# A change to a kernel

A Trainium2 kernel in Tile. Each change is traced through the code before it is run; then its result is given, and at the end why.

## The inputs

From the reference program:

~~~python
D_MODEL = 1024
BATCH = 1
SEQ = 1024
DEPTH = 1
N_MEM = 256
D_MIX = D_MODEL
ML_HEADS = 4
ML_DH = D_MIX // 2 // ML_HEADS
ML_W = ML_HEADS * ML_DH
ML_CHUNK = 64
CONV_W = 4
FX_HEADS = 8
FX_DH = (D_MIX - ML_W) // FX_HEADS
FX_W = FX_HEADS * FX_DH
Q_BLOCK = 128
X_HEADS = 4
X_DH = D_MODEL // X_HEADS
D_FF = 4 * D_MODEL
EPS = 1e-6
IN_SIZES = (2 * ML_W, ML_W, ML_W, ML_HEADS, ML_HEADS, FX_W, FX_W, FX_W, FX_HEADS)
IN_COLS = 4 * ML_W + 2 * ML_HEADS + 3 * FX_W + FX_HEADS
kernel_name = "hymba_mlstm_fox_hybrid"
_drawn_inputs = setup_inputs
def setup_inputs(seed: int = 0) -> dict:
    key = jax.random.key(seed)
    ks = jax.random.split(key, 24)
    f32 = jnp.float32
    def w(k, shape, fan_in):
        return jax.random.normal(k, shape, f32) * (fan_in ** -0.5)
    def gain(k, shape):
        return 1.0 + 0.1 * jax.random.normal(k, shape, f32)
    def small(k, shape):
        return 0.01 * jax.random.normal(k, shape, f32)
    return {
        "x": jax.random.normal(ks[0], (BATCH, SEQ, D_MODEL), f32),
        "mem": jax.random.normal(ks[1], (BATCH, N_MEM, D_MODEL), f32),
        "ln1": gain(ks[2], (DEPTH, D_MODEL)),
        "w_in": w(ks[3], (DEPTH, D_MODEL, IN_COLS), D_MODEL),
        "ml_conv_w": w(ks[4], (DEPTH, CONV_W, 2 * ML_W), CONV_W),
        "ml_conv_b": small(ks[5], (DEPTH, 2 * ML_W)),
        "ml_b_i": small(ks[6], (DEPTH, ML_HEADS)),
        "ml_b_f": 3.0 + 0.1 * jax.random.normal(ks[7], (DEPTH, ML_HEADS), f32),
        "ml_norm": gain(ks[8], (DEPTH, ML_W)),
        "fx_b_f": 3.0 + 0.1 * jax.random.normal(ks[9], (DEPTH, FX_HEADS), f32),
        "w_out": w(ks[10], (DEPTH, D_MIX, D_MODEL), D_MIX),
        "ln_x": gain(ks[11], (DEPTH, D_MODEL)),
        "ln_mem": gain(ks[12], (DEPTH, D_MODEL)),
        "w_xq": w(ks[13], (DEPTH, D_MODEL, D_MODEL), D_MODEL),
        "w_xkv": w(ks[14], (DEPTH, D_MODEL, 2 * D_MODEL), D_MODEL),
        "w_xo": w(ks[15], (DEPTH, D_MODEL, D_MODEL), D_MODEL),
        "ln2": gain(ks[16], (DEPTH, D_MODEL)),
        "w_ff1": w(ks[17], (DEPTH, D_MODEL, D_FF), D_MODEL),
        "w_ff2": w(ks[18], (DEPTH, D_FF, D_MODEL), D_FF),
        "ln_f": gain(ks[19], (D_MODEL,)),
    }
def setup_inputs(seed=0):
    import zlib
    import numpy as np
    out = dict(_drawn_inputs(seed))
    spreads = {}
    factors = {'ml_conv_b': 8.0,
     'ml_b_i': 64.0,
     'ml_b_f': 30.192,
     'fx_b_f': 31.696,
     'ln_x': 5.23,
     'ln_mem': 3.704}
    for name, (base, spread) in spreads.items():
        noise = np.random.default_rng([zlib.crc32(name.encode()), seed]).standard_normal(out[name].shape)
        drawn = base * np.exp(spread * noise) if base else spread * noise
        out[name] = __import__('jax').numpy.asarray(drawn.astype(out[name].dtype))
    for name, factor in factors.items():
        out[name] = (out[name] * factor).astype(out[name].dtype)
    return out
~~~

## The kernel

This version passes the check below. Parts that the changes do not touch are left out, as marked.

~~~python
from contextlib import ExitStack
import numpy as np
import concourse.bass as bass
import concourse.tile as tile
from concourse import mybir
from concourse._compat import with_exitstack
F32 = mybir.dt.float32
F32R = mybir.dt.float32r
AF = mybir.ActivationFunctionType
ALU = mybir.AluOpType
PSUM = bass.MemoryType.PSUM
DRAM = bass.MemoryType.DRAM
P = 128
T = 1024
TH = 512
D = 1024
KT = D // P
NM = 256
MLH = 4
FXH = 8
FXD = 64
XH = 4
DFF = 4096
KX = 1
CA, CB = {0: (2, 2), 1: (1, 2), 2: (1, 4)}[KX]
EPS = 1e-6
BIG = 1e30
def log1p_poly(degree=11):
    n = 400
    t = np.cos(np.pi * (np.arange(n) + 0.5) / n)
    x = (t + 1) / 2
    c = np.polynomial.chebyshev.Chebyshev.fit(x, np.log1p(x) / x, degree - 1, domain=[0, 1])
    return [float(v) for v in c.convert(kind=np.polynomial.Polynomial).coef[::-1]]
@with_exitstack
def hybrid_layer(ctx: ExitStack, tc: tile.TileContext, a: dict, out: bass.AP):
    nc = tc.nc
    v, s, g = nc.vector, nc.scalar, nc.gpsimd
    pool = ctx.enter_context(tc.tile_pool(name="sb", bufs=1))
    psum = ctx.enter_context(tc.tile_pool(name="ps", bufs=1, space=PSUM))
    dram = ctx.enter_context(tc.tile_pool(name="dr", bufs=1, space=DRAM))
    count = [0]
    def name(tag):
        count[0] += 1
        return f"{tag}_{count[0]}"
    def sb(tag, shape, bufs, dt=F32):
        return pool.tile(shape, dt, tag=tag, name=name(tag), bufs=bufs)
    def act(dt=F32R):
        return sb("act", [P, 8, TH], 7, dt)
    def quarters(dt=F32):
        t = act(dt).rearrange("p (i a) b -> p i (a b)", i=4)
        return [t[:, i] for i in range(4)]
    BUFS = dict(a=1, b=2, c=2, d=2, e=2, f=2, p=2, y=1)
    def w4(shape=(P, 1024), dt=F32):
        t = sb("w4", [P, 1024], 5, dt)[: shape[0]]
        return t.rearrange("p (a b) -> p a b", b=shape[2]) if len(shape) == 3 else t
    def z4():
        return sb("z4", [P, T + 3], 2)
    def w2(tag, n=512, dt=F32, p=P):
        return sb("r_" + tag, [P, 512], BUFS[tag], dt)[:p, :n]
    def col(tag, n=1, bufs=3):
        return sb("c_" + tag, [P, 8], bufs)[:, :n]
    PBUFS = dict(sc=3, mm=1, m2=1, tp=2, ov=1)
    def ps_tile(tag):
        return psum.tile([P, 512], F32, tag=tag, name=name(tag), bufs=PBUFS[tag])
    def sc():
        return ps_tile("sc")
    def tp():
        return ps_tile("tp")
    def ov_():
        return ps_tile("ov")
    turn = [0]
    banks = ["mm", "tp", "m2", "tp"]
    def mm():
        tag = banks[turn[0] % len(banks)]
        turn[0] += 1
        return ps_tile(tag)
    def const(n, shape, dt=F32):
        return pool.tile(shape, dt, tag=n, name=n, bufs=1)
# ... lines 79 to 92 left out
    vec = const("vec", [P, a["vec"].shape[1]])
    def split(hi, lo, src, scale=None):
        if scale is None:
            s.activation(hi, src, AF.Copy)
            return v.tensor_tensor(out=lo, in0=src, in1=hi.bitcast(F32), op=ALU.subtract)
        else:
            s.activation(hi, src, AF.Copy, scale=scale)
            return v.scalar_tensor_tensor(out=lo, in0=src, scalar=scale, in1=hi.bitcast(F32), op0=ALU.mult, op1=ALU.subtract)
    aid = [v]
    spare = {}
    def rotate(*tags):
        spare[tags] = spare.get(tags, -1) + 1
        return w2(tags[spare[tags] % len(tags)])
    def weights(src, n=1024):
        return weight_parts(weight_load(src, n))
    def weight_load(src, n=1024):
        raw = sb("wr", [P, 1024], 2)[:, :n]
        load(raw, src)
        return raw
    def weight_parts(raw):
        n = raw.shape[1]
        hi = sb("wh", [P, 1024], 3, F32R)[:, :n]
        lo = sb("wl", [P, 1024], 3, F32R)[:, :n]
        parts = 2 if aid[0] is g else 1
        for i in range(parts):
            c = slice(i * n // parts, (i + 1) * n // parts)
            s.activation(hi[:, c], raw[:, c], AF.Copy)
        for i in range(parts):
            c = slice(i * n // parts, (i + 1) * n // parts)
            (v if i else aid[0]).tensor_tensor(out=lo[:, c], in0=raw[:, c], in1=hi[:, c].bitcast(F32), op=ALU.subtract)
        return hi, lo
    def mm3(ps, w, x, first, last, more=False):
        nc.tensor.matmul(ps, w[1], x[0], start=first, stop=False, skip_group_check=more)
        nc.tensor.matmul(ps, w[0], x[1], start=False, stop=False, skip_group_check=more)
        nc.tensor.matmul(ps, w[0], x[0], start=False, stop=last, skip_group_check=more)
    def both(pair, f):
        return f(pair[0]), f(pair[1])
    def rsqrt_cols(out_, sums, scale, n):
        var = col("var", n)
        v.tensor_scalar(out=var, in0=sums, scalar1=scale, scalar2=EPS, op0=ALU.mult, op1=ALU.add)
        y = col("y", n)
        g.tensor_tensor(out=y, in0=var, in1=half[:, :n], op=ALU.pow)
        t = col("t", n)
        v.tensor_tensor(out=t, in0=y, in1=y, op=ALU.mult)
        v.tensor_tensor(out=t, in0=t, in1=var, op=ALU.mult)
        v.tensor_scalar(out=t, in0=t, scalar1=-0.5, scalar2=1.5, op0=ALU.mult, op1=ALU.add)
        v.tensor_tensor(out=out_, in0=y, in1=t, op=ALU.mult)
    def spread(ps, cols, n):
        for t in range(n):
            nc.tensor.matmul(ps[:, t * P : (t + 1) * P], cols[:, t : t + 1].broadcast_to([P, P]), ident, start=True, stop=True)
    def sum_cols(ps, src, n):
        for t in range(n):
            nc.tensor.matmul(ps[:, t : t + 1], src[:, t * P : (t + 1) * P], ones, start=True, stop=True)
    def square_sum(acc, x, first, by=s, add=v):
        sq = acc if first else w2("c")[:, : x.shape[-1]]
        if by is s:
            s.activation(sq, x, AF.Square)
        else:
            by.tensor_tensor(out=sq, in0=x, in1=x, op=ALU.mult)
        if not first:
            add.tensor_tensor(out=acc, in0=sq, in1=acc, op=ALU.add)
    def rsqrt_row(acc, r, nt, parts=1, bank=None):
        bank = bank or ov_
        ps = bank()
        for t in range(nt):
            for e in range(parts):
                at = (e * nt + t) * P
                nc.tensor.matmul(ps[:, t : t + 1], acc[:, at : at + P], ones, start=e == 0, stop=e == parts - 1)
        rsqrt_cols(r, ps[:, :nt], 1.0 / D, nt)
        rb = bank()
        spread(rb, r, nt)
        return rb[:, : nt * P]
    row = const("row", [P, T])
    rcol = const("rcol", [P, 8])
    def proj(w, x, tiles, kn=KT, order=None, into=None):
        wv = both(w, lambda t: t.rearrange("p (k c) -> p k c", k=kn))
        for half, n in order or [(hf, n) for n in range(tiles) for hf in range(2)]:
            ps = mm() if into is None else into
            for k in range(kn):
                mm3(ps, both(wv, lambda t: t[:, k, n * P : (n + 1) * P]), both(x[half], lambda t: t[:, k]), k == 0, k == kn - 1)
            yield n, half, ps
    VEC = {}
    at = 0
    for n_, w_ in (("ln1", 8), ("ln_x", 8), ("ln_mem", 8), ("ln2", 8), ("ln_f", 8), ("conv_w", 32), ("conv_b", 8), ("ml_norm", 4), ("b_i", 1), ("b_f", 1)):
        VEC[n_] = at
        at += w_
    load(vec, a["vec"])
    kxd = dram.tile([XH, P, 2, 2, NM], F32, name="kxd")
    vxd = dram.tile([XH, P, 2, 2, NM], F32, name="vxd")
    hmd = dram.tile([P, 2, KT, NM], F32, name="hmd")
# ... lines 183 to 198 left out
    def mem_keys(hm, n):
        w = both(weights(a["w_xk"][n]), lambda t: t.rearrange("p (k c) -> p k c", k=KT))
        ps = mm()
        for k in range(KT):
            mm3(ps[:, :NM], both(w, lambda t: t[:, k]), (hm[:, 0, k], hm[:, 1, k]), k == 0, k == KT - 1)
        lo = w2("p", NM)
        with tc.high_priority():
            v.tensor_tensor(out=lo, in0=ps[:, :NM], in1=row_m, op=ALU.mult)
        hi = w2("p", NM, F32R)
        split(hi, lo.bitcast(F32R), lo)
        load(kxd[n // 2, :, 0, n % 2], hi.bitcast(F32))
        load(kxd[n // 2, :, 1, n % 2], lo)
    def mem_values(hm, hd):
        ws = [both(weights(a["w_xv"][hd, i]), lambda t: t.rearrange("p (k c) -> p k c", k=4)) for i in range(2)]
        for t in range(2):
            ps = mm()[:, :NM]
            for k in range(KT):
                x = (hm[:, 0, k, t * P : (t + 1) * P], hm[:, 1, k, t * P : (t + 1) * P])
                mm3(ps, x, both(ws[k // 4], lambda z: z[:, k % 4]), k == 0, k == KT - 1)
            o = w2("p", dt=F32R).rearrange("p (e c) -> p e c", e=2)
            with tc.high_priority():
                split(o[:, 0], o[:, 1], ps, rcol_m[:, t : t + 1])
            load(vxd[hd, :, :, t], o.bitcast(F32))
# ... lines 222 to 225 left out
    mlqk = dram.tile([MLH, P, 4, T], F32, name="mlqk")
    ogd = dram.tile([MLH, P, T], F32, name="ogd")
    mvd = dram.tile([MLH, P, 8, 2 * P], F32, name="mvd")
    fvd = dram.tile([FXH, P, 8, 2 * FXD], F32, name="fvd")
    fqk = dram.tile([2, 2, 4, P, T], F32, name="fqk")
    def values_sink(dst, n, dim):
        def sink(t, c, ps):
            o = rotate("b", "a", "d", "e", "f").bitcast(F32R).rearrange("p (h e c) -> p h e c", h=n, e=2)
            split(o[:, :, 0], o[:, :, 1], ps.rearrange("p (h c) -> p h c", h=n), rcol[:, t : t + 1])
            load(dst[n * c : n * c + n, :, t].rearrange("h p c -> p h c"), o.bitcast(F32).rearrange("p h e c -> p h (e c)"))
        return sink
    mv_sink = values_sink(mvd, 2, P)
    fv_sink = values_sink(fvd, 4, FXD)
    def load_x(hf, i):
        for k in range(4 * i, 4 * i + 4):
            load(xs[hf][k], a["x"][:, k, hf * TH : hf * TH + TH])
    def load_x(hf, k):
        load(xs[hf][k], a["x"][:, k, hf * TH : hf * TH + TH])
# ... lines 244 to 256 left out
    def cut_x(hf, k):
        split(h[hf][0][:, k], h[hf][1][:, k], xs[hf][k], vec[:, VEC["ln1"] + k :][:, 0:1])
    def first_values(hf, k, t):
        w = both(ws[k // 4], lambda z: z[:, k % 4 * 256 : k % 4 * 256 + 256])
        mm3(tiles[hf][t], both(h[hf], lambda z: z[:, k, t * P : (t + 1) * P]), w, k == 0, k == KT - 1)
    def factors(hf):
        s.activation(row[:, hf * TH : hf * TH + TH], rsqrt_row(accs[hf], rcol[:, 4 * hf : 4 * hf + 4], 4), AF.Copy)
    for k in range(KT):
        c = slice(k % 4 * 256, k % 4 * 256 + 256)
        s.activation(ws[k // 4][0][:, c], raws[k // 4][:, c], AF.Copy)
        (g if k % 2 == 0 and k else v).tensor_tensor(out=ws[k // 4][1][:, c], in0=raws[k // 4][:, c], in1=ws[k // 4][0][:, c].bitcast(F32), op=ALU.subtract)
        cut_x(0, k)
        square_sum(accs[0], xs[0][k], k == 0, g if k % 2 else s)
        for t in range(4):
            first_values(0, k, t)
# ... lines 272 to 285 left out
    GW = 12
# ... lines 287 to 292 left out
    for hf in range(2):
        ps = mm()
        for k in range(KT):
            for p_ in (1, 0):
                nc.tensor.matmul(ps, wg[:, k], h[hf][p_][:, k], start=k == 0 and p_ == 1, stop=k == KT - 1 and p_ == 0)
        sl = slice(hf * TH, hf * TH + TH)
        for dst, q0, b in ((ii, 0, "b_i"), (lf, 64, "b_f")):
# ... lines 300 to 304 left out
    s.activation(e, lf, AF.Abs)
    s.activation(e, e, AF.Exp, scale=-1.0)
    poly = log1p_poly()
    v.tensor_scalar(out=q, in0=e, scalar1=poly[0], scalar2=poly[1], op0=ALU.mult, op1=ALU.add)
# ... lines 309 to 324 left out
    rows = dram.tile([MLH, T], F32, name="rows")
# ... lines 326 to 328 left out
    for dst, src in ((gcol, rel), (emc, top)):
        tps = ov_()
        for j in range(8):
            nc.tensor.transpose(tps[:, j * MLH : (j + 1) * MLH], src[0:MLH, j * P : (j + 1) * P], ident[:MLH, :MLH])
        s.activation(dst.rearrange("p a b -> p (a b)"), tps[:, : 8 * MLH], AF.Copy if dst is gcol else AF.Exp, scale=1.0 if dst is gcol else -1.0)
    decay = dram.tile([2, 2, GW, T], F32, name="decay")
    cut = (w4(dt=F32R)[:GW], w4(dt=F32R)[:GW])
# ... lines 336 to 339 left out
    def token_major(w_src, sink, cs=(0, 1)):
        for c in cs:
            ws = [both(weights(w_src[c, i]), lambda t: t.rearrange("p (k c) -> p k c", k=4)) for i in range(2)]
            for t in range(8):
                hf, tt = divmod(t, 4)
                ps = mm()[:, 0:256]
                for k in range(KT):
                    x = both(h[hf], lambda z: z[:, k, tt * P : (tt + 1) * P])
                    mm3(ps, x, both(ws[k // 4], lambda z: z[:, k % 4]), k == 0, k == KT - 1)
                sink(t, c, ps)
    def conv_silu(n, dst):
# ... lines 351 to 353 left out
        for _, hf, ps in proj(w, h, 1):
# ... lines 355 to 360 left out
        t = z[:, 0:T]
        s.activation(t, y, AF.Tanh, scale=0.5)
        v.scalar_tensor_tensor(out=y, in0=t, scalar=1.0, in1=y, op0=ALU.add, op1=ALU.mult)
        hi, lo = w4(dt=F32R), w4(dt=F32R)
# ... lines 365 to 367 left out
    def fx_project(which, n):
        w = weights(a["w_in"][12 + 4 * which + n])
        for _, hf, ps in proj(w, h, 1):
            lo = w2("p")
            v.scalar_tensor_tensor(out=lo, in0=ps, scalar=1.0 if which else FXD ** -0.5, in1=row[:, hf * TH : hf * TH + TH], op0=ALU.mult, op1=ALU.mult)
            hi = w2("p", dt=F32R)
            split(hi, lo.bitcast(F32R), lo)
            load(fqk[which, 0, n, :, hf * TH : hf * TH + TH], hi.bitcast(F32))
            load(fqk[which, 1, n, :, hf * TH : hf * TH + TH], lo)
    def ml_gate(hd):
        og = w4()
        for _, hf, ps in proj(weights(a["w_in"][8 + hd]), h, 1):
            o = og[:, hf * TH : hf * TH + TH]
            v.tensor_tensor(out=o, in0=ps, in1=row[:, hf * TH : hf * TH + TH], op=ALU.mult)
            s.activation(o, o, AF.Tanh, scale=0.5)
        load(ogd[hd], og)
    token_major(a["w_mv"], mv_sink, (1,))
    token_major(a["w_fv"], fv_sink)
    mem_prepare()
    for hd in range(MLH):
        conv_silu(hd, mlqk[hd, :, 0:2])
        fx_project(0, hd)
        fx_project(1, hd)
        conv_silu(MLH + hd, mlqk[hd, :, 2:4])
        ml_gate(hd)
    mix = dram.tile([2, 2, P, KT, TH], F32, name="mix")
    class Head:
        def __init__(self, hd):
            self.hd = hd
        def load(self):
            hd = self.hd
            t = act()
            for i in range(4):
                load(t[:, 2 * i : 2 * i + 2].rearrange("p a b -> p (a b)").bitcast(F32), mlqk[hd, :, i])
            qk = [t[:, 2 * i : 2 * i + 2].rearrange("p a b -> p (a b)") for i in range(4)]
            self.q, self.k = qk[:2], qk[2:]
            mv = [sb(t, [P, 1024], 3, F32R) for t in ("wh", "wl")]
            for i in range(2):
                load(mv[i].bitcast(F32), mvd[hd, :, 4 * i : 4 * i + 4].rearrange("p t c -> p (t c)"))
            self.mv = [mv[j // 4][:, j % 4 * 256 : j % 4 * 256 + 256] for j in range(8)]
            self.dens, self.sqs = col("dens", 8), col("sqs", 8)
            self.nums = []
        def state(self):
            hd, k = self.hd, self.k
            cols = col("m", 8, 1)
            m0, self.m1, self.n, wc = (cols[:, i:j] for i, j in ((0, 1), (1, 2), (2, 3), (4, 8)))
            load(m0, rows[hd : hd + 1, TH - 1 : TH].broadcast_to([P, 1]))
            s.activation(wc, gcol[:, 0:4, hd], AF.Exp, bias=m0)
            v.tensor_scalar(out=wc, in0=wc, scalar1=float(P) ** -0.5, scalar2=None, op0=ALU.mult)
            v.tensor_scalar(out=self.m1, in0=m0, scalar1=-1.0, scalar2=None, op0=ALU.mult)
            kf = w2("c")
            g.tensor_tensor(out=kf, in0=k[0][:, :TH].bitcast(F32), in1=k[1][:, :TH].bitcast(F32), op=ALU.add)
            kt = mm()
            for j in range(4):
                nc.tensor.transpose(kt[:, j * P : (j + 1) * P], kf[:, j * P : (j + 1) * P], ident)
            kw = w2("c")
            v.tensor_tensor(
                out=kw.rearrange("p (j c) -> p j c", j=4),
                in0=kt.rearrange("p (j c) -> p j c", j=4),
                in1=wc.rearrange("p (j o) -> p j o", o=1).broadcast_to([P, 4, P]),
                op=ALU.mult,
            )
            kh, kl = w2("d", dt=F32R), w2("e", dt=F32R)
            split(kh, kl, kw)
            ps = mm()
            for j in range(4):
                for t in (kl, kh):
                    nc.tensor.matmul(ps[:, 0:256], t[:, j * P : (j + 1) * P], self.mv[j], start=j == 0 and t is kl, stop=j == 3 and t is kh)
            for j in range(4):
                nc.tensor.matmul(ps[:, 256:257], kw[:, j * P : (j + 1) * P], ones, start=j == 0, stop=j == 3, skip_group_check=True)
            c32 = w2("c", P)
            s.activation(c32, ps[:, P : 2 * P], AF.Copy)
            v.tensor_tensor(out=c32, in0=ps[:, 0:P], in1=c32, op=ALU.add)
            c2 = w2("y", 2 * P, F32R)
            self.c = c2[:, 0:P], c2[:, P:]
            v.tensor_copy(self.n, ps[:, 256:257])
            split(*self.c, c32)
        def carry(self):
            hd, q = self.hd, self.q
            e = w2("c")
            load(e, rows[hd : hd + 1, TH:].broadcast_to([P, TH]))
            s.activation(e, e, AF.Exp, bias=self.m1)
            ps = mm()
            mm3(ps, self.c, both(q, lambda t: t[:, TH:]), True, True)
            num, den = w2("f"), w2("b")
            v.tensor_tensor(out=num, in0=ps, in1=e, op=ALU.mult)
            g.tensor_tensor(out=den, in0=q[0][:, TH:].bitcast(F32), in1=q[1][:, TH:].bitcast(F32), op=ALU.add)
            v.scalar_tensor_tensor(out=den, in0=den, scalar=self.n, in1=e, op0=ALU.mult, op1=ALU.mult)
            self.num1, self.den1 = num, den
        def half(self, hf):
            hd, q, k = self.hd, self.q, self.k
            nmb = w2("a")
            load(nmb, rows[hd : hd + 1, hf * TH : hf * TH + TH].broadcast_to([P, TH]))
            num = ps_tile("mm")
            acc = self.den1 if hf else w2("b")
            last = 4 * hf + 3
            for j in range(4 * hf, last + 1):
                d0 = j - 4 * hf
                c0 = min(d0 * P, 256)
                sp = ps_tile("m2")
                ks = both(k, lambda z: z[:, j * P : (j + 1) * P])
                mm3(sp[:, c0:], ks, both(q, lambda z: z[:, hf * TH + c0 : hf * TH + TH]), True, True)
                wt = acc if j == 0 else w2("c")
                s.activation(wt[:, c0:], nmb[:, c0:], AF.Exp, bias=gcol[:, j, hd : hd + 1])
                n_ = d0 * P + P - c0
                g.affine_select(out=wt[:, c0 : c0 + n_], in_=wt[:, c0 : c0 + n_], pattern=[[1, n_]], compare_op=ALU.is_ge, fill=0.0, base=c0 - d0 * P, channel_multiplier=-1)
                v.scalar_tensor_tensor(out=wt[:, c0:], in0=sp[:, c0:], scalar=float(P) ** -0.5, in1=wt[:, c0:], op0=ALU.mult, op1=ALU.mult)
                wh, wl = w2("d", dt=F32R), w2("e", dt=F32R)
                split(wh[:, c0:], wl[:, c0:], wt[:, c0:])
                if j:
                    g.tensor_tensor(out=acc[:, c0:], in0=wt[:, c0:], in1=acc[:, c0:], op=ALU.add)
                vj = self.mv[j]
                mm3(num[:, c0:], (vj[:, :P], vj[:, P:]), (wh[:, c0:], wl[:, c0:]), d0 == 0, j == last)
                yield
            sq = w2("c")
            if hf:
                nsb = self.num1
                v.tensor_tensor(out=nsb, in0=num, in1=nsb, op=ALU.add)
                s.activation(sq, nsb, AF.Square)
            else:
                nsb = w2("f")
                s.activation(nsb, num, AF.Copy)
                s.activation(sq, num, AF.Square)
            ps = ps_tile("m2")
            sum_cols(ps[:, 0:4], acc, 4)
            sum_cols(ps[:, 4:8], sq, 4)
            s.activation(self.dens[:, 4 * hf : 4 * hf + 4], ps[:, 0:4], AF.Abs)
            v.tensor_copy(self.sqs[:, 4 * hf : 4 * hf + 4], ps[:, 4:8])
            self.nums.append(nsb)
        def close(self):
            hd, dens, sqs, fac = self.hd, self.dens, self.sqs, col("fac", 8)
            og = w4()
            load(og, ogd[hd])
            v.tensor_tensor(out=dens, in0=dens, in1=emc[:, :, hd], op=ALU.max)
            rd = col("rd", 8)
            v.reciprocal(rd, dens)
            v.tensor_tensor(out=sqs, in0=sqs, in1=rd, op=ALU.mult)
            v.tensor_tensor(out=sqs, in0=sqs, in1=rd, op=ALU.mult)
            rsqrt_cols(fac, sqs, 1.0 / P, 8)
            v.tensor_tensor(out=fac, in0=fac, in1=rd, op=ALU.mult)
            for hf in range(2):
                fb = mm()
                spread(fb, fac[:, 4 * hf : 4 * hf + 4], 4)
                y = self.nums[hf]
                v.scalar_tensor_tensor(out=y, in0=y, scalar=vec[:, VEC["ml_norm"] + hd : VEC["ml_norm"] + hd + 1], in1=fb, op0=ALU.mult, op1=ALU.mult)
                v.scalar_tensor_tensor(out=y, in0=og[:, hf * TH : hf * TH + TH], scalar=1.0, in1=y, op0=ALU.add, op1=ALU.mult)
                yh, yl = w2("y", dt=F32R), y.bitcast(F32R)
                split(yh, yl, y, 0.5)
                load(mix[hf, 0, :, hd], yh.bitcast(F32))
                load(mix[hf, 1, :, hd], yl.bitcast(F32))
    stacks = []
    for _ in range(2):
        t = act().rearrange("p a b -> p (a b)").rearrange("p (i c) -> p i c", i=4)
        g.memset(t[0:FXD, 2:4].bitcast(F32), 0.0)
        g.memset(t[32:34, 2].bitcast(F32), 1.0)
        g.memset(t[0:2, 3].bitcast(F32), 1.0)
        stacks.append(t)
    def fx_load(hd):
        n, e = divmod(hd, 2)
        hs = stacks[hd % 2]
        rng = slice(e * FXD, e * FXD + FXD)
        lo_, up = slice(0, FXD), slice(FXD, P)
        for rows_, i, which, part in ((lo_, 0, 0, 0), (up, 0, 0, 1), (lo_, 1, 1, 0), (up, 1, 1, 0), (up, 2, 0, 0), (up, 3, 1, 1)):
            load(hs[rows_, i].bitcast(F32), fqk[which, part, n, rng, :])
        for at_, i, sign in ((0, 2, 0), (32, 3, 1)):
            load(hs[at_ : at_ + 2, i].bitcast(F32), decay[sign, :, MLH + hd, :])
    fvs = {}
    def fv_load(hd):
        fvs[hd] = w4((P, 8, P), F32R)
        load(fvs[hd].bitcast(F32), fvd[hd])
    def fx_scores(hd, hf):
        pt = act(F32).rearrange("p a b -> p (a b)").rearrange("p (i c) -> p i c", i=4)
        return pt, fx_score_tiles(hd, hf, pt)
    def fx_score_tiles(hd, hf, pt):
        qs, kh, qs2, kl = (stacks[hd % 2][:, i] for i in range(4))
        for d in range(4):
            i = 4 * hf + d
            wid = (i + 1) * P
            it = slice(i * P, (i + 1) * P)
            mxs, dens, fac = col("mx", 2), col("den", 2), col("rden", 2)
            parts = [(c0, min(c0 + 512, wid)) for c0 in range(0, wid, 512)]
            for e, (c0, c1) in enumerate(parts):
                sp = sc()
                c2 = max(c1, c0 + 256)
                nc.tensor.matmul(sp[:, : c2 - c0], qs2[:, it], kl[:, c0:c2], start=True, stop=False)
                nc.tensor.matmul(sp[:, : c2 - c0], qs[:, it], kh[:, c0:c2], start=False, stop=c1 < wid)
                if c1 == wid:
                    nc.tensor.matmul(sp[:, c1 - c0 - P : c1 - c0], identb, causal, start=False, stop=True)
                v.tensor_reduce(out=mxs[:, e : e + 1], in_=sp[:, : c1 - c0], axis=mybir.AxisListType.X, op=ALU.max, negate=True)
                s.activation(pt[:, d, c0:c1], sp[:, : c1 - c0], AF.Exp, bias=mxs[:, e : e + 1], accum_out=dens[:, e : e + 1])
            if hf:
                m = col("t", 1)
                v.tensor_tensor(out=m, in0=mxs[:, 0:1], in1=mxs[:, 1:2], op=ALU.min)
                s.activation(fac, mxs, AF.Exp, scale=-1.0, bias=m)
                v.tensor_tensor(out=dens, in0=dens, in1=fac, op=ALU.mult)
                v.tensor_tensor(out=dens[:, 0:1], in0=dens[:, 0:1], in1=dens[:, 1:2], op=ALU.add)
                v.reciprocal(dens[:, 0:1], dens[:, 0:1])
                v.tensor_scalar(out=fac, in0=fac, scalar1=dens[:, 0:1], scalar2=None, op0=ALU.mult)
            else:
                v.reciprocal(fac[:, 0:1], dens[:, 0:1])
            for e, (c0, c1) in enumerate(parts):
                g.tensor_scalar(out=pt[:, d, c0:c1], in0=pt[:, d, c0:c1], scalar1=fac[:, e : e + 1], scalar2=1.0, op0=ALU.mult, op1=ALU.mult)
            yield
    def fx_values(hd, hf, pt, om):
        rng = slice(hd % 2 * FXD, hd % 2 * FXD + FXD)
        last = 4 * hf + 3
        ov = ov_()
        for j in range(last + 1):
            d0 = max(0, j - 4 * hf)
            c0 = min(d0 * P, 256)
            ps = tp()
            for d in range(d0, 4):
                nc.tensor.transpose(ps[:, d * P : (d + 1) * P], pt[:, d, j * P : (j + 1) * P], ident)
# ... lines 581 to 588 left out
            nc.tensor.matmul(ov[:, c0:], vt, ph[:, c0:], start=False, stop=j == last)
            yield
        t = w2("p")
        s.activation(t[0:FXD], ov[FXD:], AF.Copy)
        v.tensor_tensor(out=om[rng, hf * TH : hf * TH + TH], in0=ov[0:FXD], in1=t[0:FXD], op=ALU.add)
    x1d = dram.tile([2, P, KT, TH], F32, name="x1d")
    def mix_load(k0, k1, hf):
        t = act().rearrange("p (e k) c -> p e k c", e=2)
        for p_ in range(2):
            load(t[:, p_, : k1 - k0].bitcast(F32), mix[hf, p_, :, k0:k1])
        return [(t[:, 0, k], t[:, 1, k]) for k in range(k1 - k0)]
    def mix_tile(k, hf):
        t = w2("b", dt=F32R), w2("c", dt=F32R)
        for p_ in range(2):
            load(t[p_].bitcast(F32), mix[hf, p_, :, k])
        return t
    def out_proj(w_src, src, hf, sink):
        kn = len(src)
        per = w_src.shape[2] // (kn * P)
        for n in range(KT):
            if n % per == 0:
                w = both(weights(w_src[n // per], kn * per * P), lambda t: t.rearrange("p (k c) -> p k c", k=kn))
            at_ = n % per * P
            ps = mm()
            for k in range(kn):
                mm3(ps, both(w, lambda t: t[:, k, at_ : at_ + P]), src[k], k == 0, k == kn - 1)
            sink(n, hf, ps)
            yield
    def half_sink(n, hf, ps):
        t = rotate("p", "a")
        load(t, a["x"][:, n, hf * TH : hf * TH + TH])
        with tc.high_priority():
            v.tensor_tensor(out=t, in0=ps, in1=t, op=ALU.add)
        load(x1d[hf, :, n], t)
    banks[:] = ["mm", "m2"]
    fx_load(0)
    fv_load(0)
    fx_load(1)
    fv_load(1)
    heads = [Head(hd) for hd in range(MLH)]
    heads[0].load()
    heads[1].load()
    def first_half(hd):
        heads[hd].state()
        yield
        yield from heads[hd].half(0)
    def second_half(hd):
        heads[hd].carry()
        yield
        yield from heads[hd].half(1)
        if hd + 2 < MLH:
            heads[hd + 2].load()
        yield
        heads[hd].close()
    def memory():
        hm = act().rearrange("p a b -> p (a b)").rearrange("p (e k c) -> p e k c", e=2, k=KT)
        load(hm.bitcast(F32), hmd)
        for n in range(8):
            mem_keys(hm, n)
            yield
        for n in range(XH):
            mem_values(hm, n)
            yield
    def first_out():
        for hf in range(2):
            src = mix_load(0, MLH, hf) + [mix_tile(k, hf) for k in range(MLH, MLH + KX)]
            yield from out_proj(a["w_out_a"], src, hf, half_sink)
    mem_steps, out_steps = memory(), first_out()
    def some(steps, n):
        for _ in range(n):
            if next(steps, 0) == 0:
                return
    def merged(*threads):
        done = [0] * len(threads)
        while any(done[i] < n for i, (_, n) in enumerate(threads)):
            i = min((i for i in range(len(threads)) if done[i] < threads[i][1]), key=lambda i: (done[i] + 0.5) / threads[i][1])
            done[i] += 1
            if next(threads[i][0], 0) == 0:
                done[i] = threads[i][1]
    def fx_group(hd, hf, pt, om):
        yield from fx_values(hd, hf, pt, om)
        if hd % 2:
            o = om[:, hf * TH : hf * TH + TH]
            hi, lo = w2("y", dt=F32R), o.bitcast(F32R)
            split(hi, lo, o)
            load(mix[hf, 0, :, MLH + hd // 2], hi.bitcast(F32))
            load(mix[hf, 1, :, MLH + hd // 2], lo.bitcast(F32))
    SIDE = "AB.AB.AB.AB....."
    groups = [(hd, hf) for hd in range(FXH) for hf in range(2)]
    pt, steps = fx_scores(*groups[0])
    some(steps, 9)
    ml = 0
    for at, (hd, hf) in enumerate(groups):
        if hd % 2 == 0 and hf == 0:
            om = z4()[:, :T]
        threads = [(fx_group(hd, hf, pt, om), 9 if hf else 5)]
        if at + 1 < len(groups):
            pt, steps = fx_scores(*groups[at + 1])
            threads.append((steps, 5))
        if SIDE[at] in "AB":
            threads.append(((first_half if SIDE[at] == "A" else second_half)(ml), 7))
            ml += SIDE[at] == "B"
        elif at < 11:
            threads.append((mem_steps, 3))
        else:
            if at == 11:
                threads.append((mem_steps, 4))
            threads.append((out_steps, 2))
        merged(*threads)
        if hf and hd + 2 < FXH:
            fx_load(hd + 2)
            fv_load(hd + 2)
    some(out_steps, 99)
    aid[0] = v
    banks[:] = ["mm", "tp", "m2", "tp"]
    mix_fx = [mix_load(MLH + KX, KT, hf) for hf in range(2)]
    h2 = []
    mix_done = []
    for hf in range(2):
        hi, lo = act(), act()
        acc = w2("b")
        def full_sink(n, hf, ps):
            t = rotate("p", "d", "e")
            load(t, x1d[hf, :, n])
            v.tensor_tensor(out=t, in0=ps, in1=t, op=ALU.add)
            done = load(x1d[hf, :, n], t)
            if hf == 0 and n == KT - 1:
                mix_done.append(done)
            split(hi[:, n], lo[:, n], t, vec[:, VEC["ln_x"] + n :][:, 0:1])
            square_sum(acc, t, n == 0, add=g)
        some(out_proj(a["w_out_b"], mix_fx[hf], hf, full_sink), 99)
        s.activation(row[:, hf * TH : hf * TH + TH], rsqrt_row(acc, col("r", 4), 4), AF.Copy)
        h2.append((hi, lo))
    def cross_head(hd, hf, oh, ol):
        kx, vx = w4(dt=F32R), w4(dt=F32R)
# ... lines 724 to 728 left out
        for kk in range(2):
            t = [rotate(*tags).bitcast(F32R) for tags in ((("b",), ("c",)), (("p",), ("a", "y")))[kk]]
            for _, _, ps in proj(weights(a["w_xq"][2 * hd + kk]), h2, 1, order=[(hf, 0)], into=sc()):
                qf = w2("f")
                v.scalar_tensor_tensor(out=qf, in0=ps, scalar=1.0 / 16.0, in1=row[:, hf * TH : hf * TH + TH], op0=ALU.mult, op1=ALU.mult)
                split(*t, qf)
            q.append(t)
        pts = [(w2("d", dt=F32R), w2("e", dt=F32R)) for _ in range(2)]
        pr = z4()[:, :T].rearrange("p (i c) -> p i c", i=4)
        den, rden, mxc = col("den", 4), col("rden", 4), col("mx", 4)
        sps = [sc().rearrange("p (i c) -> p i c", i=2) for _ in range(2)]
        for i in range(4):
# ... lines 741 to 762 left out
    for hf in range(2):
        oh, ol = act(), act()
        for hd in range(XH):
            cross_head(hd, hf, oh, ol)
        os_.append((oh, ol))
    x2d = dram.tile([P, KT // 2, 2, 2, TH], F32, name="x2d")
    banks[:] = ["mm", "tp", "m2", "tp"]
    room = [t[:, c : c + TH] for t in (w4() for _ in range(5)) for c in (0, TH)] + [w2(t) for t in ("d", "e", "f") * 2]
    ys, rbs = [room[4:12], room[12:] + room[:4]], []
    for hf in range(2):
# ... lines 773 to 781 left out
        if hf == 0:
            rbs.append(rsqrt_row(acc, col("r", 4), 4))
    NB = 8
    ORDER = ("11", "t1", "t3", "t2", "21", "t4", "22")
    right = [dram.tile([7, P, 2, 2, TH], F32, name=f"right{b}") for b in range(NB - 1)]
    plain = dram.tile([4, P, 2, 2, TH], F32, name="plain")
    cycle = ("sc", "mm", "tp", "sc", "m2", "tp", "sc", "ov")
    def bank():
        turn[0] += 1
        return ps_tile(cycle[turn[0] % 8])
    def sub(out_, x, y, by=v):
        by.tensor_tensor(out=out_, in0=x, in1=y, op=ALU.subtract)
    def h_tile():
        t = act()
        return t[:, 0:4], t[:, 4:8]
    H = {c: h_tile() for c in ("11", "21")}
    def raw_pair(p_, n0, n1):
        raws = [sb("wr", [P, 1024], 2) if p_ % 2 else z4()[:, :1024] for _ in range(2)]
        for raw, n in zip(raws, (n0, n1)):
            load(raw, a["w_ff1"][n])
        return raws
# ... lines 803 to 805 left out
    def left_up(p_, group):
# ... lines 807 to 812 left out
        if group == 0:
            h22, l22 = (w2(t, dt=F32R) for t in ("bc" if p_ else "ay"))
            split(h22, l22, x22)
            cuts[p_, 4] = both((h22, l22), lambda t: t.rearrange("p (k c) -> p k c", k=4))
# ... lines 817 to 825 left out
    RIGHTS = {1: "11", 2: "21", 5: "t1", 6: "t2", 3: "22", 7: "t3", 4: "t4"}
    NP = len(todo)
    both_of = lambda p_: [(q_, i) for i in RIGHTS for q_ in (p_, p_ + 1)]
    jobs = both_of(0)
    for p_ in range(2, NP - 2):
        jobs += [(p_, 1)] + ([(p_ - 1, 4)] if p_ > 2 else []) + [(p_, i) for i in (5, 2, 6, 3, 7)]
    jobs += [(NP - 2, 1), (NP - 3, 4)] + both_of(NP - 2)[1:]
    GROUP = {1: 0, 2: 0, 5: 1, 6: 1, 7: 2, 3: 2}
    first = {}
    for at, (p_, i) in enumerate(jobs):
        if i in GROUP:
            first.setdefault((p_, GROUP[i]), at)
    prep = sorted(first, key=first.get)
    LEAD = 5
    def prepare(at):
        while prep and first[prep[0]] <= at + LEAD:
            left_up(*prep.pop(0))
    def cut_h(c, hf, ks=range(4)):
        k0 = 4 if c in ("21", "22", "t4") else 0
        for k in ks:
            ins = split(H[c][0][:, k], H[c][1][:, k], ys[hf][k0 + k])
        return ins
    def scale_h(hf, ks):
        for k in ks:
            v.scalar_tensor_tensor(out=ys[hf][k], in0=ys[hf][k], scalar=vec[:, VEC["ln2"] + k : VEC["ln2"] + k + 1], in1=rbs[hf], op0=ALU.mult, op1=ALU.mult)
# ... lines 851 to 875 left out
    def squared(x, y):
        s.activation(x, y, AF.Relu)
        s.activation(x, x, AF.Square)
    class Pair:
        def __init__(self, p_):
            self.p_ = p_
            self.u = {}
        def add(self, out_, ps, x):
            v.tensor_tensor(out=out_, in0=ps, in1=x, op=ALU.add)
        def run(self, i, l):
            r = H[RIGHTS[i]]
# ... lines 887 to 890 left out
            for k in range(4):
                mm3(ps, both(l, lambda t: t[:, k]), both(r, lambda t: t[:, k]), i in (1, 5, 6) and k == 0, k == 3, True)
            u = self.u
            if i == 1:
                self.p1 = w2("p") if 1 < self.p_ < NP - 2 else row[:, TH * (self.p_ % 2) :][:, :TH]
                s.activation(self.p1, ps, AF.Copy)
            elif i == 2:
                u["11"] = rotate("a", "y") if self.p_ > 1 else w2("p")
                squared(u["11"], ps)
            elif i == 5:
# ... lines 901 to 903 left out
            elif i in (6, 3):
                if "12" not in u:
                    u["12"] = w2("f")
                    self.add(u["12"], ps, self.p1)
                else:
                    self.add(u["12"], ps, u["12"])
                    squared(u["12"], u["12"])
# ... lines 911 to 917 left out
    def put(dst, x):
        hi = rotate("d", "e").bitcast(F32R)
        split(hi, x.bitcast(F32R), x)
        load(dst[0], hi.bitcast(F32))
        load(dst[1], x)
# ... lines 923 to 927 left out
        def one():
            sub(t1, u12, u11)
            put(to("11"), u11)
        def two():
            x = w4()
            t[2], t[4] = x[:, :TH], x[:, TH:]
            sub(t[2], u22, t1)
            sub(u12, u22, u12, g)
            put(to("t1"), t1)
        def four():
            sub(t[4], t[2], u21)
            put(to("22"), u22)
        return [one, two, lambda: put(to("t3"), u12), four, lambda: put(to("21"), u21), lambda: put(to("t2"), t[2]), lambda: put(to("t4"), t[4])]
    def put_plain(k, pair):
        f = lambda i, hf: lambda: put([plain[2 * i + k, :, p_, hf] for p_ in range(2)], pair.u[f"{i + 1}{hf + 1}"])
        return [f(i, hf) for hf in range(2) for i in range(2)]
    rbs.append(rsqrt_row(acc, col("r", 4), 4, bank=sc))
    start_up()
    pairs = {}
    later = []
    for at, (p_, i) in enumerate(jobs):
        prepare(at)
        if later:
            later.pop(0)()
        pair = pairs.setdefault(p_, Pair(p_))
        pair.run(i, cuts.pop((p_, i)))
        if i == 4:
            b, k = todo[p_][:2]
            later += put_right(b, k, pair) if b < NB - 1 else put_plain(k, pair)
            del pairs[p_]
    for f in later:
        f()
    after = [None]
    def left(src):
        q = sb("wr", [P, 1024], 2)
        after[0] = load(q, src)
        q = q.rearrange("p (q c) -> p q c", q=4)
        q21, q11, q12, q22 = (q[:, i] for i in range(4))
        sums = z4()[:, :1024].rearrange("p (q c) -> p q c", q=4)
        s1, s2, s3, s4 = (sums[:, i] for i in range(4))
        for o, x, y, op in ((s1, q21, q22, ALU.add), (s2, s1, q11, ALU.subtract), (s3, q11, q21, ALU.subtract), (s4, s2, q12, ALU.subtract)):
            g.tensor_tensor(out=o, in0=x, in1=y, op=op)
        hq, lq = (w4(dt=F32R)[:, :768].rearrange("p (q c) -> p q c", q=3) for _ in range(2))
        split(hq, lq, q[:, 1:])
        hs, ls = (sb(t, [P, 1024], 3, F32R).rearrange("p (q c) -> p q c", q=4) for t in ("wh", "wl"))
        split(hs, ls, sums)
        f = lambda hi, lo, i: both((hi, lo), lambda t: t[:, i].rearrange("p (k c) -> p k c", k=2))
        return {1: f(hq, lq, 0), 2: f(hq, lq, 1), 3: f(hs, ls, 3), 4: f(hq, lq, 2), 5: f(hs, ls, 0), 6: f(hs, ls, 1), 7: f(hs, ls, 2)}
    SEVEN = (1, 5, 7, 6, 2, 4, 3)
    def rights(b, at):
        t = act()
        n = min(2, 7 - at)
        for e in range(n):
            load(t[:, 4 * e : 4 * e + 4].bitcast(F32), right[b][at + e].rearrange("p e k c -> p (e k) c"))
        return {SEVEN[at + e]: (t[:, 4 * e : 4 * e + 2], t[:, 4 * e + 2 : 4 * e + 4]) for e in range(n)}
    x2 = []
    def x2_load(m):
        if m % 2 == 0:
            x2.append(act(F32).rearrange("p (m i h) c -> p m i h c", m=2, i=2))
        load(x2[m // 2][:, m % 2], x2d[:, m])
    steps = [(b, m) for b in range(NB - 1) for m in range(4)]
# ... lines 989 to 995 left out
    def distances(op, m):
        x = x2[m // 2][:, m % 2]
        for i, hf in ((0, 1), (1, 0)):
            g.tensor_tensor(out=x[:, i, hf], in0=x[:, i, hf], in1=x[:, 1, 1], op=op)
    for at, (b, m) in enumerate(steps):
        now = lefts
        if m == 0:
            r_now, r = r, {}
        if at + 1 < len(steps):
            b1, m1 = steps[at + 1]
            lefts = left(a["w_ff2q"][b1, m1])
        with tc.issue_after(after[0].ins):
            if at < 3:
                x2_load(at + 1)
            if b + 1 < NB - 1:
                for i in ((), (), (0,), (2, 4, 6))[m]:
# ... lines 1012 to 1017 left out
        for i, of, y, op in ((1, 1, x22, ALU.add), (5, 5, x22, ALU.add), (7, 7, x22, ALU.add), (6, 6, x22, ALU.add), (2, 1, x11, ALU.add), (4, 5, x21, ALU.subtract), (3, 7, x12, ALU.subtract)):
# ... lines 1019 to 1021 left out
            for k in range(2):
                mm3(ps, both(now[i], lambda t: t[:, k]), both(r_now[i], lambda t: t[:, k]), of == i and k == 0, k == 1, True)
            v.tensor_tensor(out=y, in0=y, in1=ps, op=op)
        if b == NB - 2:
            distances(ALU.add, m)
    us = []
    for i in range(2):
        t = act()
        for e in range(2):
            load(t[:, 4 * e : 4 * e + 4].bitcast(F32), plain[2 * i + e].rearrange("p e h c -> p (e h) c"))
            us.append(both((0, 2), lambda z: t[:, 4 * e + z : 4 * e + z + 2].rearrange("p h c -> p (h c)")))
    w = {}
    ends = []
    def finish(acc, hf, c0, wid, parts):
        rb = rsqrt_row(acc, col("r", wid // P), wid // P, parts, bank)
        at_ = slice(hf * TH + c0, hf * TH + c0 + wid)
        s.activation(row[:, at_], rb, AF.Copy)
        for k in range(0, KT, 2):
            y = x2[k // 4][:, k // 2 % 2, :, hf, c0 : c0 + wid]
            by, rb_ = (v, rb) if k < (6 if c0 else 4 if hf else 0) else (g, row[:, at_])
            by.tensor_tensor(out=y, in0=y, in1=rb_.rearrange("p (o c) -> p o c", o=1).broadcast_to([P, 2, wid]), op=ALU.mult)
            load(out[:, k : k + 2, hf * TH + c0 : hf * TH + c0 + wid], y)
    for hf, c0, c1, order in ((0, 0, TH, range(KT)), (1, 0, 256, range(KT)), (1, 256, TH, (6, 7, 4, 5, 2, 3, 0, 1))):
        wid = c1 - c0
        parts = 1 if wid == TH else 2
        acc = w2("b")
        for n in order:
# ... lines 1049 to 1054 left out
            v.tensor_tensor(out=y, in0=ps, in1=y, op=ALU.add)
            if n == order[-1] and parts == 2:
                s.activation(acc[:, wid:], y, AF.Square)
            else:
                square_sum(acc[:, :wid], y, n == order[0])
            s.activation(y, y, AF.Copy, scale=vec[:, VEC["ln_f"] + n :][:, 0:1])
            if hf == 0 or c0 == 0 and n < 2:
                if n % 2:
                    del w[n // 2]
            if ends and n == order[1]:
                finish(*ends.pop())
        ends.append((acc, hf, c0, wid, parts))
    finish(*ends.pop())
def _layout(i):
    f = lambda n: np.asarray(i[n])
    fm = lambda x: np.ascontiguousarray(x.T.reshape(8, 128, -1).transpose(1, 0, 2))
    vc = lambda x: x.reshape(-1, 128).T
    w_in = f("w_in")[0]
# ... lines 1073 to 1085 left out
    return {
        "x": fm(f("x")[0]),
        "mem": fm(f("mem")[0]),
        "vec": np.ascontiguousarray(vec),
        "w_gate": np.ascontiguousarray(np.concatenate([part(3), part(4), part(8)], axis=1).reshape(8, 128, 16).transpose(1, 0, 2)),
# ... lines 1091 to 1103 left out
def kernel(**inputs):
    import concourse.bacc as _bacc
    from concourse.bass_utils import run_bass_kernel_spmd as _run
    arrays = _layout(inputs)
    nc = _bacc.Bacc("TRN2", target_bir_lowering=False, num_devices=1)
    aps = {n: nc.dram_tensor(n, x.shape, mybir.dt.from_np(x.dtype), kind="ExternalInput").ap() for n, x in arrays.items()}
    out = nc.dram_tensor("out", [P, KT, T], F32, kind="ExternalOutput").ap()
    with tile.TileContext(nc, schedule_with_timeline_sim=True) as tc:
        hybrid_layer(tc, aps, out)
    r = _run(nc, [arrays], core_ids=[0])
    y = r.results[0]["out"]
    return np.ascontiguousarray(y.transpose(2, 1, 0)).reshape(1, T, D)
~~~

## The check

Each version is built for the chip and then run in the instruction-level simulator with its race detector on. The run must end, and the outputs must be finite and agree with the reference within bounds. A version can fail by a data race, a semaphore race, a deadlock, NaN or inf, wrong values, a read of memory that it has not written, or a refusal by the build. The simulator fills memory that was never written with NaN and refuses most reads of bytes that still belong to an earlier tile. Tile gives a tile its slot at its first write; tiles of one tag take their slots in the order in which the code first writes them, while other ready work may be reordered; a deadlock over slots is found when the kernel is built.

## Change 1, to the kernel above

~~~diff
--- before.py
+++ after.py
@@ -128,10 +128,14 @@
     def both(pair, f):
         return f(pair[0]), f(pair[1])
     def rsqrt_cols(out_, sums, scale, n):
+        for _ in rsqrt_steps(out_, sums, scale, n):
+            pass
+    def rsqrt_steps(out_, sums, scale, n):
         var = col("var", n)
         v.tensor_scalar(out=var, in0=sums, scalar1=scale, scalar2=EPS, op0=ALU.mult, op1=ALU.add)
         y = col("y", n)
         g.tensor_tensor(out=y, in0=var, in1=half[:, :n], op=ALU.pow)
+        yield
         t = col("t", n)
         v.tensor_tensor(out=t, in0=y, in1=y, op=ALU.mult)
         v.tensor_tensor(out=t, in0=t, in1=var, op=ALU.mult)
@@ -405,7 +409,7 @@
             for i in range(2):
                 load(mv[i].bitcast(F32), mvd[hd, :, 4 * i : 4 * i + 4].rearrange("p t c -> p (t c)"))
             self.mv = [mv[j // 4][:, j % 4 * 256 : j % 4 * 256 + 256] for j in range(8)]
-            self.dens, self.sqs = col("dens", 8), col("sqs", 8)
+            self.dens, self.sqs = col("dens", 8, 2), col("sqs", 8, 2)
             self.nums = []
         def state(self):
             hd, k = self.hd, self.k
@@ -417,6 +421,7 @@
             v.tensor_scalar(out=self.m1, in0=m0, scalar1=-1.0, scalar2=None, op0=ALU.mult)
             kf = w2("c")
             g.tensor_tensor(out=kf, in0=k[0][:, :TH].bitcast(F32), in1=k[1][:, :TH].bitcast(F32), op=ALU.add)
+            yield
             kt = mm()
             for j in range(4):
                 nc.tensor.transpose(kt[:, j * P : (j + 1) * P], kf[:, j * P : (j + 1) * P], ident)
@@ -429,6 +434,7 @@
             )
             kh, kl = w2("d", dt=F32R), w2("e", dt=F32R)
             split(kh, kl, kw)
+            yield
             ps = mm()
             for j in range(4):
                 for t in (kl, kh):
@@ -447,6 +453,7 @@
             e = w2("c")
             load(e, rows[hd : hd + 1, TH:].broadcast_to([P, TH]))
             s.activation(e, e, AF.Exp, bias=self.m1)
+            yield
             ps = mm()
             mm3(ps, self.c, both(q, lambda t: t[:, TH:]), True, True)
             num, den = w2("f"), w2("b")
@@ -495,16 +502,17 @@
             v.tensor_copy(self.sqs[:, 4 * hf : 4 * hf + 4], ps[:, 4:8])
             self.nums.append(nsb)
         def close(self):
-            hd, dens, sqs, fac = self.hd, self.dens, self.sqs, col("fac", 8)
+            hd, dens, sqs, fac = self.hd, self.dens, self.sqs, col("fac", 8, 2)
             og = w4()
             load(og, ogd[hd])
             v.tensor_tensor(out=dens, in0=dens, in1=emc[:, :, hd], op=ALU.max)
-            rd = col("rd", 8)
+            rd = col("rd", 8, 2)
             v.reciprocal(rd, dens)
             v.tensor_tensor(out=sqs, in0=sqs, in1=rd, op=ALU.mult)
             v.tensor_tensor(out=sqs, in0=sqs, in1=rd, op=ALU.mult)
-            rsqrt_cols(fac, sqs, 1.0 / P, 8)
+            yield from rsqrt_steps(fac, sqs, 1.0 / P, 8)
             v.tensor_tensor(out=fac, in0=fac, in1=rd, op=ALU.mult)
+            yield
             for hf in range(2):
                 fb = mm()
                 spread(fb, fac[:, 4 * hf : 4 * hf + 4], 4)
@@ -515,6 +523,7 @@
                 split(yh, yl, y, 0.5)
                 load(mix[hf, 0, :, hd], yh.bitcast(F32))
                 load(mix[hf, 1, :, hd], yl.bitcast(F32))
+                yield
     stacks = []
     for _ in range(2):
         t = act().rearrange("p a b -> p (a b)").rearrange("p (i c) -> p i c", i=4)
@@ -556,7 +565,7 @@
                 v.tensor_reduce(out=mxs[:, e : e + 1], in_=sp[:, : c1 - c0], axis=mybir.AxisListType.X, op=ALU.max, negate=True)
                 s.activation(pt[:, d, c0:c1], sp[:, : c1 - c0], AF.Exp, bias=mxs[:, e : e + 1], accum_out=dens[:, e : e + 1])
             if hf:
-                m = col("t", 1)
+                m = col("fm", 1)
                 v.tensor_tensor(out=m, in0=mxs[:, 0:1], in1=mxs[:, 1:2], op=ALU.min)
                 s.activation(fac, mxs, AF.Exp, scale=-1.0, bias=m)
                 v.tensor_tensor(out=dens, in0=dens, in1=fac, op=ALU.mult)
@@ -629,17 +638,15 @@
     heads[0].load()
     heads[1].load()
     def first_half(hd):
-        heads[hd].state()
+        yield from heads[hd].state()
         yield
         yield from heads[hd].half(0)
     def second_half(hd):
-        heads[hd].carry()
+        yield from heads[hd].carry()
         yield
         yield from heads[hd].half(1)
         if hd + 2 < MLH:
             heads[hd + 2].load()
-        yield
-        heads[hd].close()
     def memory():
         hm = act().rearrange("p a b -> p (a b)").rearrange("p (e k c) -> p e k c", e=2, k=KT)
         load(hm.bitcast(F32), hmd)
@@ -685,8 +692,10 @@
         if at + 1 < len(groups):
             pt, steps = fx_scores(*groups[at + 1])
             threads.append((steps, 5))
+        if at and SIDE[at - 1] == "B":
+            threads.append((heads[ml - 1].close(), 5))
         if SIDE[at] in "AB":
-            threads.append(((first_half if SIDE[at] == "A" else second_half)(ml), 7))
+            threads.append(((first_half if SIDE[at] == "A" else second_half)(ml), 8))
             ml += SIDE[at] == "B"
         elif at < 11:
             threads.append((mem_steps, 3))
~~~

### Trace

1. The hunks in order.
   - `rsqrt_cols` becomes a drain loop over the new generator `rsqrt_steps`, which yields after the `g` pow (tags `c_var`, `c_y`, `c_t`).
   - `Head.load`: `dens` and `sqs` go from 3 slots to 2.
   - `state`: yields after `kf` and after the split into `kh, kl`. `carry`: a yield after the Exp on `e`.
   - `close`: `fac` and `rd` go to 2 slots. The method becomes a generator with a yield inside `rsqrt_steps`, one after `fac`, and one per `hf`.
   - `fx_score_tiles`: `m` moves from tag `c_t` to `c_fm`.
   - `first_half` and `second_half` use `yield from`, and `second_half` no longer closes.
   - The group loop appends `heads[ml - 1].close()` with count 5 in the group after a B, and A/B threads get count 8.

2. `rsqrt_cols`. Could the pow or the multiplies be lost? `for _ in rsqrt_steps(...): pass` drains the generator, so the same instructions are emitted in the same order for all direct callers. `var` and `y` are written before the yield and read after it. `c_fm` gets a [P, 8] slot set of 32 bytes times 3, and `dens`, `sqs`, `fac` and `rd` each give back 32 bytes per partition, so the column space falls by 32 bytes net. Space is no concern.

3. Do two slots suffice for `dens`? `heads[0]` and `heads[1]` call `col` at the start. Head 2 calls `col` at the end of its B predecessor (at = 1), before head 0 closes at at = 2. A slot is taken at the first write, though, and head 2 first writes `dens` in `half(0)` at at = 6. Head 0's last read is in its close at at = 2, so at most one or two tiles are alive. Closed.

4. Are all steps run? `merged` stops a thread after n calls of `next`.
   - `first_half`: 2 yields in `state`, 1 between, 4 in `half(0)`. Seven yields, and call 8 runs the tail. Count 8 fits.
   - `second_half`: 1 in `carry`, 1 between, 4 in `half(1)`. Call 7 runs the tail and the head load. Count 8 fits.
   - `close`: 1 + 1 + 2 = 4 yields, and call 5 ends it. Count 5 fits.
   
   A bare yield gives None, and `None == 0` is False, so no thread is cut short.

5. Which head closes? `SIDE = "AB.AB.AB.AB....."` has B at 1, 4, 7, 10. `ml` is raised there to 1, 2, 3, 4, so at = 2, 5, 8, 11 close heads 0, 1, 2, 3. The indices are right, and every head closes once.

6. Tiles held over the moved close. `self.nums` holds the two `r_f` slots until close. Between at = 1 and at = 2 the side threads are `mem_steps`, which use `r_p`, and the score tiles. The next writer of `r_f` is `carry` of head 1 at at = 4, after head 0's close. `r_b` holds `den1`, last read by `sum_cols` in `half(1)`. For these tiles no slot is asked for before its owner's last read is emitted.

7. PSUM. `banks[:] = ["mm", "m2"]` with one slot each. Does any `mm()` tile live over a new yield? In `state`, `kt` is last read by the multiply into `kw`, before the second yield. `ps` is taken and read with no yield between. In `close`, `fb` is used and dropped before the yield. In groups 2, 5, 8 and 11 neither `half` nor its `num` is live. Nothing is held across a step, and the writes to `y` (`r_y`, one slot) are likewise split and stored at once.

8. `c_t` and `c_fm`. `rsqrt_steps` writes `t` only after its yield and finishes with it at the next one, and the score tile now uses its own tag. `m` is written by `v.tensor_tensor` before the Exp reads it as bias. Legal operands.

9. Who reads what close writes? `close` stores `mix[hf, 0, :, hd]` and `mix[hf, 1, :, hd]`. Readers of columns 0 to 3 are in `first_out`: `mix_load(0, MLH, hf)` loads `mix[hf, p_, :, 0:4]`, that is, all four heads. Formerly head 3 closed in the last step of the B thread at at = 10, before the first `out_steps` call at at = 11. Now head 3 closes in group 11 itself. Does the read still come after the write?

10. Run `merged` for at = 11. Threads in list order: `fx_group` (5, 1) with n = 9, scores with n = 5, close with n = 5, `mem_steps` with n = 4, `out_steps` with n = 2. The choice takes the least `(done + 0.5) / n`.
    - close: 0.1, 0.3, 0.5, 0.7, 0.9.
    - `out_steps`: 0.25, 0.75.
    
    The keys alone fix the merge, whatever the other threads do. Close call 1 (0.1) emits through the pow. Then `out_steps` call 1 (0.25) starts `first_out` with `hf = 0`, emitting `mix_load(0, 4, 0)`, `mix_tile(4, 0)` and the first output tile. Close call 2 (0.3) emits `fac`. Only call 3 (0.5) stores `mix[0, 0, :, 3]` and `mix[0, 1, :, 3]`.

11. Could the scheduler set this right? Dependencies are recorded as instructions are traced, so the later store is ordered after the earlier load as write-after-read and the load has no writer to wait for. Does anything else write that column earlier? `fx_group` stores at index `MLH + hd // 2`, at least 4, and other heads store at 0, 1, 2. `mix` has one DRAM slot and is written only by these lines, so column 3 of half 0 holds never-written bytes when it is loaded.

12. What follows on a chip: the unwritten words enter `src[3]`, go through `mm3` into every `ps` of half 0 and by `half_sink` into `x1d[0]`. The second half is loaded at the ninth `out_steps` step, in group 15, after close is done, so it is sound.

13. Places partly left out (`fx_values`, `run`, `left_up` and others) do not decide this.

14. Weighing. Step counts, slots, banks and tags close. The one fault is the load in group 11 of `mix[0, :, :, 3]` before the store that fills it. It is fixed by the tracing order and met on every schedule. The forecast is a read of never-written DRAM bytes. The NaN with which the simulator fills those bytes would be the consequence. A report of that NaN is the nearest alternative.

Verdict before the run: it reads memory that it has not written, or goes out of bounds (chance of passing: 3 in 100).

### Result

The version produced NaN or inf.

~~~text
NonfiniteError: mix_2797 has 65536 nan elements, 25%
~~~

## Trying a fix

Step 10 found this fault. The 65536 NaN elements of `mix_2797` are 128 × 512, one column; 25% makes the whole 262144, the four columns of `mix_load(0, MLH, 0)`. A repair must trace head 3's stores before the first `out_steps` call; starting that thread in group 12 does.

~~~diff
--- before.py
+++ after.py
@@ -698,10 +698,8 @@
             threads.append(((first_half if SIDE[at] == "A" else second_half)(ml), 8))
             ml += SIDE[at] == "B"
-        elif at < 11:
-            threads.append((mem_steps, 3))
+        elif at < 12:
+            threads.append((mem_steps, 4 if at == 11 else 3))
         else:
-            if at == 11:
-                threads.append((mem_steps, 4))
-            threads.append((out_steps, 2))
+            threads.append((out_steps, 4 if at == 12 else 2))
         merged(*threads)
         if hf and hd + 2 < FXH:
~~~

Group 11 now runs all five calls of head 3's close, and both halves of column 3 are stored before group 12 traces the load. Four output steps in group 12 keep ten in the loop, so the second half's load stays in group 15. The `act` demand in group 12 is two stacks, two score tiles and one mix tile, within seven. The remaining risk is a slot order that involves left-out lines of `fx_values`, or a later fault that the NaN hid; both look small. Chance of passing: 90 in 100.

The patched version passed the check.

The run confirms that starting `out_steps` in group 12 removes the NaN, and no second fault showed; the patched version was not run on a chip. The patch cures the order and keeps every split of the change. It no longer interleaves the output projection with group 11. That is more than the fault needed: only the third close call had to come before the first output step, and the half 1 stores had to come only before the ninth, so not all of head 3's stores had to precede the first call. The four output steps in group 12 were not tested alone.

## Why change 1 failed

Tile takes a dependency from the order in which the code writes the instructions, so a load written before the store gets no wait for it, on any schedule. This comes from the code's order and the check's NaN fill. Before the change the call order protected the load: `second_half` ended in `close()`, one group ahead of any `out_steps`. On a chip (not run) the load would take whatever DRAM held there and carry it into `x1d[0]`.

The trace in hindsight. The cause forecast was right; the message reports the NaN that the unwritten bytes held, which step 14 named as the consequence. Step 10 decided it, and its keys recount correctly.

Two side steps are false. Step 6: "The next writer of `r_f` is `carry` of head 1 at at = 4"; it is `nsb = w2("f")` in `half(0)` of head 1, at `at` = 3, still after head 0's close at 2. Step 7: "the writes to `y` (`r_y`, one slot)"; `y = self.nums[hf]` lies in `r_f`, and `yh` is the `r_y` tile.

Step 13 sets left-out lines aside. The result settles the DRAM order in group 11; the patched version keeps the same slots and the counts of step 4, takes `out_steps` out of group 11 and gives it four calls in group 12.

To carry over. When a block that stores to a tile moves into another interleaved thread, work out the order in which the merge calls the threads that store to that tile and load from it, and check that each store is traced before the first load that needs its bytes.
